# A change to a kernel

A Trainium2 kernel in raw Bass. Each change is traced through the code before it is run; then its result is given, and at the end why.

## The inputs

From the reference program:

~~~python
D_MODEL = 2048
BATCH = 1
SEQ = 256
DEPTH = 1
N_Q_HEADS = 16
N_KV_HEADS = 4
Q_GROUP = N_Q_HEADS // N_KV_HEADS
HEAD_DIM = 128
WINDOW = 128
BLOCK = 128
ATTN_WIDTH = N_Q_HEADS * HEAD_DIM
KV_WIDTH = N_KV_HEADS * HEAD_DIM
SSM_WIDTH = D_MODEL // 2
SSM_GROUP = 16
SSM_GROUPS = SSM_WIDTH // SSM_GROUP
SSM_STATE = 64
DT_MIN = 1e-3
DT_MAX = 1e-1
PEER_HEADS = 8
N_KEYS = 128
N_EXPERTS = N_KEYS * N_KEYS
PEER_QDIM = 256
PEER_HALF = PEER_QDIM // 2
PEER_TOPK = 16
PEER_TOKEN_BLOCK = 128
RMS_EPS = 1e-6
IN_WIDTH = ATTN_WIDTH + 2 * KV_WIDTH + SSM_WIDTH + 2 * D_MODEL
IN_SPLITS = (ATTN_WIDTH, ATTN_WIDTH + KV_WIDTH, ATTN_WIDTH + 2 * KV_WIDTH,
             ATTN_WIDTH + 2 * KV_WIDTH + SSM_WIDTH,
             ATTN_WIDTH + 2 * KV_WIDTH + SSM_WIDTH + D_MODEL)
DEPTH_2 = 2
N_MIXERS = 2
N_LAYERS_A = (DEPTH_2 + 1) // 2
N_LAYERS_B = DEPTH_2 // 2
DSA_PATTERNS = ((128, 1), (512, 4), (2048, 16))
DSA_GROUPS = len(DSA_PATTERNS)
DSA_HEADS = 16
DSA_HEAD_DIM = 128
def setup_inputs(seed=0):
    out = dict(first_inputs(seed))
    for name, value in second_inputs(seed + 1).items():
        if name != "x":
            out[name + "_2"] = value
    return out
def setup_inputs(seed=0):
    import zlib
    import numpy as np
    out = dict(_drawn_inputs(seed))
    spreads = {}
    factors = {'mix_norm_g': 4.53,
     'q_norm_g': 8.0,
     'k_norm_g': 8.0,
     'attn_sink': 5.259,
     'ssm_a_re': 8.0,
     'ssm_b_re': 3.217,
     'ssm_b_im': 3.179,
     'ssm_c_re': 3.21,
     'ssm_c_im': 3.207,
     'ffn_norm_g': 3.057,
     'mla_q_norm_2': 8.0,
     'mla_kv_norm_2': 8.0,
     'ln_g_2': 3.99,
     'ln_b_2': 3.876}
    for name, (base, spread) in spreads.items():
        noise = np.random.default_rng([zlib.crc32(name.encode()), seed]).standard_normal(out[name].shape)
        drawn = base * np.exp(spread * noise) if base else spread * noise
        out[name] = __import__('jax').numpy.asarray(drawn.astype(out[name].dtype))
    for name, factor in factors.items():
        out[name] = (out[name] * factor).astype(out[name].dtype)
    return out
~~~

## The kernel

This version passes the check below. Parts that the changes do not touch are left out, as marked.

~~~python
from contextlib import ExitStack
import numpy as np
import concourse.bass as bass
from concourse import mybir
F32 = mybir.dt.float32
F32R = mybir.dt.float32r
I32 = mybir.dt.int32
U32 = mybir.dt.uint32
ALU = mybir.AluOpType
ACT = mybir.ActivationFunctionType
AX_X = mybir.AxisListType.X
ds = bass.ds
P = 128
SEQ = 256
NT = SEQ // P
D = 2048
KT = D // P
NC = 512
PK = 2
PARTS = KT // PK
RING = 4
HEADS = 16
HD = 128
QUAD = NC // HD
# ... lines 25 to 38 left out
TOPK = 16
WINDOW = 128
NKEYS = 128
# ... lines 42 to 45 left out
ROPE_B = 64
RMS_EPS = 1e-6
# ... lines 48 to 65 left out
ROWS = 4
NVEC = 42
# ... lines 68 to 72 left out
        at, n = CONST[name]
# ... lines 74 to 88 left out
def after(n, lead=0):
    return n + 1 + lead
W_U, W_G, W_K, W_V, W_Q, W_GLU, W_O, W_OUT, W_PQ = 0, 2, 10, 11, 12, 16, 20, 24, 28
W_DSA = 32
# ... lines 93 to 113 stand in the diff
A_GLU, A_O, A_OUT = PARTS * (W_GLU - W_V), PARTS * (W_O - W_V), PARTS * (W_OUT - W_V)
A_END = A_OUT + PARTS * 4
# ... lines 116 to 137 left out
def a_place(u):
    return (u + PARTS // 2) % PARTS
# ... lines 140 to 148 left out
    for kind, h, n in order:
        other = {"up": "down", "down": "up"}[kind]
        ends = (kind, h) in (("down", 0), ("up", ROW_HEADS - 1))
        place = (other if ends and n % (2 * ROWS) >= ROWS else kind, n % ROWS)
# ... lines 153 to 158 left out
PAIR_SLABS = 5
# ... lines 160 to 169 left out
    cols = []
# ... lines 171 to 174 left out
        for kind, which in PAIR_ORDER:
# ... lines 176 to 198 left out
        half = 2 if p < 3 else 1
# ... lines 200 to 218 left out
        at = M_PART["z", i, PARTS - 1] + 2
# ... lines 220 to 230 left out
    for kind, i, u in M_ORDER:
# ... lines 232 to 242 left out
    at = 0
# ... lines 244 to 260 left out
        self.tensor, self.at, self.end = tensor, start, end
    def take(self, *shape):
        n = int(np.prod(shape))
        v = self.tensor[:, self.at:self.at + n]
        self.at += n
        assert self.at <= self.end, (self.at, self.end)
        if len(shape) > 1:
            names = " ".join("abcde"[:len(shape)])
            v = v.rearrange(f"p ({names}) -> p {names}", **dict(zip("abcde", shape)))
        return v
def program(nc, I, out, table, stream, wide, narrow, early, matrices):
    ctx = ExitStack()
    with ctx:
# ... lines 274 to 278 left out
        arena = ctx.enter_context(nc.sbuf_tensor("arena", [P, WIDTH], F32))
        w_hi = ctx.enter_context(nc.sbuf_tensor("weights_high", [P, RING, PK, NC], F32R))
        w_lo = ctx.enter_context(nc.sbuf_tensor("weights_low", [P, RING, PK, NC], F32R))
        XH = ctx.enter_context(nc.sbuf_tensor("input_high", [P, KT, SEQ], F32R))
        XL = ctx.enter_context(nc.sbuf_tensor("input_low", [P, KT, SEQ], F32R))
        PS = ctx.enter_context(nc.psum_tensor("products", [P, 8, NC], F32))
        TURN_BANK, SCORE_BANK, P_BANK, O_BANK = 4, 4, 6, 7
        KEY_BANKS = (6, 0, 0, 0)
        def sem(name):
            return ctx.enter_context(nc.semaphore(name))
        cols = Columns(arena, 0, WIDTH)
        const = cols.take(N_CONST)
        ring = cols.take(RING, PK, NC)
        X = cols.take(NT, D)
        early_in = cols.take(NVEC + PAIRS)
        vec = early_in[:, 0:NVEC]
        small = Columns(arena, cols.at, cols.at + 170)
        eps_rms, eps_ln, half_pi = small.take(1), small.take(1), small.take(1)
        full_sq, full_root, full_inv = small.take(NT), small.take(NT), small.take(NT)
        head_sq, head_root, head_inv = small.take(2 * QUAD), small.take(2 * QUAD), small.take(2 * QUAD)
# ... lines 299 to 312 left out
        cols = Columns(arena, phase, WIDTH)
# ... lines 314 to 327 left out
        QT = cols.take(2, QUAD, SEQ)
        PA = cols.take(2, NT, SEQ)
# ... lines 330 to 332 left out
        cols = Columns(arena, shared, WIDTH)
        BP = cols.take(UNITS, 2, CHUNK, 2, SSM_C)
        BT = cols.take(2, UNITS, P)
# ... lines 336 to 353 left out
        cos_t, sin_t = in_x.take(2, 4 * CHUNKS), in_x.take(2, 4 * CHUNKS)
# ... lines 355 to 361 stand in the diff
        QK = cols.take(QUAD, SEQ)
        KK = cols.take(QUAD, NKEYS)
        key_scores = cols.take(NT, QUAD, NKEYS)
# ... lines 365 to 367 left out
        top_v = cols.take(NT * QUAD, TOPK)
        top_i = cols.take(NT * QUAD, TOPK).bitcast(U32)
        top_f = cols.take(NT * QUAD, TOPK)
# ... lines 371 to 377 stand in the diff
        gate_e = cols.take(NT * 2, TOPK)
# ... lines 379 to 385 left out
        cols = Columns(arena, phase, WIDTH)
# ... lines 387 to 398 left out
        QKD = cols.take(2, NG, 2, SEQ)
        VD = cols.take(2, NG, NT, HD)
        ZD = cols.take(2, SEQ)
        PD = cols.take(NT, NG * SEQ)
# ... lines 403 to 407 left out
        cols = Columns(arena, second, WIDTH)
        kpe_rows = cols.take(NT, 2, ROPE_B)
        KPE = cols.take(2, SEQ)
        QM, QPM, KM = cols.take(2, 2, SEQ), cols.take(2, SEQ), cols.take(2, 2, SEQ)
        qpe_rows = cols.take(2, NT, 2, ROPE_B)
        VM = cols.take(2, NT, 2, HD)
        PM = cols.take(2, NT, SEQ)
        PTM = cols.take(2, 3 * P)
        assert cols.at <= ROUNDED
        cols = Columns(arena, ROUNDED, WIDTH)
        CH, CL = cols.take(2 * QR // P, SEQ), cols.take(2 * QR // P, SEQ)
        ZM = cols.take(HEADS, SEQ)
        cols = Columns(same, 0, WIDTH - ROUNDED)
        CHR, CLR = cols.take(2 * QR // P, SEQ), cols.take(2 * QR // P, SEQ)
# ... lines 422 to 424 left out
        w_hif = w_hi[:].rearrange("p s k n -> p s (k n)")
        w_lof = w_lo[:].rearrange("p s k n -> p s (k n)")
        ringf = ring.rearrange("p s k n -> p s (k n)")
        part_in = [sem(f"part_in{s}") for s in range(RING)]
        hi_made = sem("hi_made")
        lo_made = sem("lo_made")
        parts_used = sem("parts_used")
        turned_hi = sem("turned_hi")
        lhs_hi, lhs_lo = sem("lhs_hi"), sem("lhs_lo")
        evac = [sem("evac_even"), sem("evac_odd")]
        turn_ready = sem("turn_ready")
        turned = sem("turned")
        const_in, x_in, vec_in, sink_in = sem("const_in"), sem("x_in"), sem("vec_in"), sem("sink_in")
# ... lines 438 to 443 stand in the diff
        bias_ready, exp_done, p_ready = sem("bias_ready"), sem("exp_done"), sem("p_ready")
# ... lines 445 to 457 left out
        gain_in, keys_in = sem("gain_in"), sem("keys_in")
        key_scores_made, key_scores_in, tops_read = sem("key_scores_made"), sem("key_scores_in"), sem("tops_read")
        gate_args, gate_exps = sem("gate_args"), sem("gate_exps")
        h2_ready = sem("h2_ready")
# ... lines 462 to 473 left out
        def fill(sp, w, lead, sources, parts=range(PARTS)):
            for u in parts:
                if PARTS * w + u >= RING:
                    sp.wait_ge(lo_made, PARTS * w + u - RING + 1 + PARTS * lead)
                sp.dma_start(ring[:, u % RING, :, 0:sources[u].shape[-1]], sources[u]).then_inc(part_in[u % RING], 16)
        def parts_of(weights, col, width=NC):
            v = weights.rearrange("(s k p) n -> s p k n", k=PK, p=P)
            return [v[s, :, :, ds(col, width)] for s in range(v.shape[0])]
        def bank(b):
            return 2 * (b % 2)
        def split_hi(act, w, lead, parts, widths=FULL):
            for u in parts:
                act.wait_ge(part_in[u % RING], 16 * (PARTS // RING * w + u // RING + 1) + 16 * (PARTS // RING) * lead)
                if PARTS * w + u >= RING:
                    act.wait_ge(parts_used, PARTS * w + u - RING + 1 + PARTS * lead)
                at = slice(0, widths[u])
                nc.scalar.activation(w_hi[:, u % RING, :, at], ring[:, u % RING, :, at], ACT.Copy).then_inc(hi_made, 1)
# ... lines 491 to 493 left out
        def split_lo(eng, ops, w, lead, parts, widths=FULL):
            for u in parts:
                eng.wait_ge(hi_made, PARTS * w + u + 1 + PARTS * lead)
                at = slice(0, widths[u])
                ops.tensor_tensor(w_lo[:, u % RING, :, at], ring[:, u % RING, :, at],
                                  w_hi[:, u % RING, :, at].bitcast(F32), op=ALU.subtract).then_inc(lo_made, 1)
        def lhs_split_hi(act, src, pairs, to=0):
# ... lines 501 to 503 left out
        def lhs_split_lo(dve, first, src, n_pairs, to=0):
# ... lines 505 to 517 left out
        def turn_lo(dve, first, x, gain=None, pairs=range(KT // 2)):
# ... lines 519 to 550 left out
        def made(eng, w, lead=0, part=PARTS - 1):
            eng.wait_ge(parts_used, PARTS * w + part + 1 + PARTS * lead)
        def moved(eng, b, lead=0):
            eng.wait_ge(evac[b % 2], 2 * (b // 2) + 2 + lead)
        def turn(pe, x, lead, blocks, need=None):
            if x >= 2:
                pe.wait_ge(turned, (x - 1 if need is None else need) + lead)
                if blocks[0].shape[1] != P:
                    pe.sem_inc(apart["pe"], 1)
            at = 0
            for b in blocks:
                k, n = b.shape
                nt = nc.tensor.transpose(PS[0:n, TURN_BANK + x % 2, at:at + k], b, ident[0:k, 0:k])
                at += k
            nt.then_inc(turn_ready, 1)
# ... lines 566 to 570 left out
        def take_turn(act, x, lead, dst, gain=None):
            act.wait_ge(turn_ready, after(x, lead))
            b = TURN_BANK + x % 2
            for k in range(2):
                kw = {} if gain is None else {"scale": gain(k)}
                mv = nc.scalar.activation(dst[:, k], PS[:, b, k * SEQ:(k + 1) * SEQ], ACT.Copy, **kw)
            mv.then_inc(turned, 1)
# ... lines 578 to 584 left out
        def row_roots(act, src, scr, n):
            for t in range(NT):
                nc.scalar.activation(scr, src[:, t], ACT.Square, accum_out=full_sq[:, t:t + 1])
                act.drain()
            nc.scalar.activation(full_root, full_sq, ACT.Sqrt, scale=1.0 / n, bias=eps_rms).then_inc(roots, 1)
# ... lines 590 to 656 left out
        A_TURN_BANK, A_SCORE_BANK = 4, 5
        def a_part(pe, a):
            slab, u = W_V + a // PARTS, a % PARTS
            if a < A_GLU:
                product(pe, slab - W_V + B_V, 0, slab, 0, range(PARTS), part_range=[u])
            elif a < A_O:
# ... lines 663 to 665 left out
                else:
                    product(pe, b + 1, 0, slab, 0, range(PARTS // 2, PARTS), part_range=[u - PARTS // 2])
            else:
# ... lines 669 to 678 stand in the diff
                    pe.wait_ge(p_ready, after(H_A + h))
# ... lines 680 to 709 left out
            if j is not None:
# ... lines 711 to 713 left out
                pe.wait_ge(turned, after(X_K + j - 1))
# ... lines 715 to 718 left out
                nt.then_inc(turn_ready, 1)
            u = a_late_turn(a, A_OUT)
            if u is not None:
                pe.wait_ge(merged, 1 + u // 2 + 1)
                pe.wait_ge(score_read, 1 + HEADS)
# ... lines 724 to 733 stand in the diff
                    act.wait_ge(p_turned, 1 + after(h))
                    act.wait_ge(pv_made, 1 + max(h - 1, 0))
                    nc.scalar.activation(PTA[:, h % 2], PS[:, P_BANK], ACT.Copy).then_inc(pt_ready, 1)
                if k == 4:
                    act.wait_ge(pv_made, 1 + after(h))
                    nc.scalar.activation(YT[:, h], o_bank("A", h), ACT.Copy).then_inc(o_read, 1)
            j = a_turn(a)
            if j is not None:
# ... lines 742 to 744 left out
                act.wait_ge(turn_ready, after(X_K + j))
                if i >= 2:
                    act.wait_ge(score_made, QUAD * (i - 1))
                nc.scalar.activation(dst[:, 2 * u:2 * u + 2], PS[:, A_TURN_BANK].rearrange("p (k t) -> p k t", k=2), ACT.Copy,
                                     scale=gain).then_inc(turned, 1)
# ... lines 750 to 783 left out
            if 0 <= i < 4 and m == PARTS // 2:
                made(act, W_GLU + i, 0, PARTS // 2 - 1)
                wait_from(act, gated, i)
                nc.scalar.activation(gate_rows[:, 0], PS[:, bank(0):bank(0) + 2], ACT.Sigmoid).then_inc(evac[0], 2)
            u = a_late_turn(a, A_OUT)
            if u is not None:
                x, to = X_MER + u, 2 * a_place(u)
                made(act, W_O + 3, 0, u)
                act.wait_ge(turn_ready, after(x))
                for k in range(2):
                    mv = nc.scalar.activation(XH[:, to + k], PS[:, TURN_BANK + x % 2, k * SEQ:(k + 1) * SEQ], ACT.Copy)
# ... lines 795 to 811 stand in the diff
            i, m = divmod(a - 2 * PARTS, PARTS)
# ... lines 813 to 872 left out
            if u is not None:
                x, to = X_MER + u, 2 * a_place(u)
                dve.wait_ge(turned_hi, R_MER + u + 1)
                for k in range(2):
                    mv = nc.vector.tensor_tensor(XL[:, to + k], PS[:, TURN_BANK + x % 2, k * SEQ:(k + 1) * SEQ],
                                                 XH[:, to + k].bitcast(F32), op=ALU.subtract)
                mv.then_inc(turned, 1)
            i, m = divmod(a - A_OUT, PARTS)
            if 1 <= i <= 4 and m == 0:
# ... lines 882 to 884 left out
                made(dve, W_OUT + i - 1)
# ... lines 886 to 898 stand in the diff
            p, m = divmod(n, PAIR_PARTS)
# ... lines 900 to 903 left out
        D_TURN_BANK, D_SCORE_BANK = 4, 5
        D_BLOCKS = ((0, 0), (0, 1), (1, 1))
        def head_pe(pe, hh, k):
            p, head, buf = hh // 2, H_D + hh, hh % 2
            slab = B_DSA + PAIR_SLABS * p
# ... lines 909 to 978 left out
                nc.vector.tensor_tensor(YD[:, hh], o_bank("D", hh), ZD[:, buf], op=ALU.mult).then_inc(o_read, 1)
# ... lines 980 to 1105 left out
        def mla_emptied(eng, kind, i, so_far=2):
# ... lines 1107 to 1364 left out
        def rope(dve, src, dst, cos, sin, half, signal, amount, w=None):
# ... lines 1366 to 1478 left out
        CHOICES = 7
        CHOSEN = ((0, 0, 1), (0, 1, 2), (0, 2, 4), (1, 0, 4), (2, 0, 4), (3, 0, 4))
        def choose(dve, chosen, step):
            V = nc.vector
            r, m0, m1 = CHOSEN[chosen]
            m, ms = m1 - m0, slice(m0, m1)
            f4 = top_f.rearrange("p (m s) k -> p m s k", s=2)[:, ms]
            hv = hot.rearrange("p m (k a) -> p m k a", a=TOPK)[:, ms]
            lists = range(2 * m0, 2 * m1)
# ... lines 1488 to 1494 stand in the diff
            if step == 1:
                V.tensor_copy(top_f[:, 2 * m0:2 * m1], top_i[:, 2 * m0:2 * m1])
                v4 = top_v.rearrange("p (m s) k -> p m s k", s=2)[:, ms]
# ... lines 1498 to 1503 left out
            if step == 3:
# ... lines 1505 to 1507 left out
                V.tensor_scalar(half_i[:, 1, ms], best_i[:, ms], 15, None, ALU.bitwise_and)
                V.tensor_tensor(gate_e[:, ms], best_v[:, ms], best_v[:, ms, 0:1].to_broadcast([P, m, TOPK]), op=ALU.subtract)\
# ... lines 1510 to 1519 stand in the diff
                dve.drain()
                V.tensor_reduce(picked[:, s, ms], hv, AX_X, ALU.add)
                dve.drain()
            if step == 5:
# ... lines 1524 to 1526 left out
                V.tensor_copy(experts.rearrange("p r t h k -> p r (t h) k")[:, r, ms], index_f[:, ms]).then_inc(experts_ready, 1)
            if step == 6:
                dve.wait_ge(gate_exps, chosen + 1)
# ... lines 1530 to 1536 left out
        SUM_BANKS = (2, 3, 6, 7)
# ... lines 1538 to 1562 left out
        def dot_row(dve, h, n):
            t = h // 2 % 2
            row_here(dve, "down", h, n)
            row = row_place("down", h, n)
            nc.vector.scalar_tensor_tensor(out=row, in0=row, scalar=1.0, in1=h2[:, t],
                                           op0=ALU.mult, op1=ALU.mult, accum_out=acts[:, h % 2, n:n + 1])\
                .then_inc(down_used, 1)
            if n == TOPK - 1:
                dve.drain()
                nc.vector.memset(spare, 0.0).then_inc(dots_ready, 1)
# ... lines 1573 to 1575 left out
        def add_row(dve, h, n):
# ... lines 1577 to 1579 left out
            nc.vector.scalar_tensor_tensor(out=X[:, 1], in0=row_place("up", h, n), scalar=weights[:, h % 2, n:n + 1],
                                           in1=X[:, 1], op0=ALU.mult, op1=ALU.add).then_inc(up_added, 1)
# ... lines 1582 to 1590 left out
                a.then_inc(sums_read, 1)
        def sum_row(pe, h, n):
# ... lines 1593 to 1600 stand in the diff
            row = row_place("up", h, n)
            pe.wait_ge(diag_ready, d + 1)
            last = h % 2 and (n == TOPK - 1 or by_dve(h, n + 1) and n == TOPK - 2)
            for q in range(4):
                mm = nc.tensor.matmul(PS[:, SUM_BANKS[q]], diag[:, d % ROWS], row[:, q * NC:(q + 1) * NC],
                                      start=h % 2 == 0 and n == 0, stop=bool(last))
            mm.then_inc(up_used, 1)
# ... lines 1608 to 1610 left out
        def spread_weight(act, h, n):
# ... lines 1612 to 1614 left out
            if d >= ROWS:
                act.wait_ge(up_used, d - ROWS + 1)
# ... lines 1617 to 1623 stand in the diff
            else:
                pe.wait_ge(x2_ready, q + 1)
            turn(pe, X_DSA_IN + 4 * t + q, 0, [X[:, t, k * P:(k + 1) * P] for k in range(4 * q, 4 * q + 4)])
        def half_turn_act(act, t, q):
            x = X_DSA_IN + 4 * t + q
            act.wait_ge(turn_ready, after(x))
            if t == 0 and q == 0:
                made(act, W_PQ + 3)
            nc.scalar.activation(XH[:, 4 * q:4 * q + 4, t * P:(t + 1) * P],
                                 PS[:, TURN_BANK + x % 2].rearrange("p (k t) -> p k t", k=4), ACT.Copy).then_inc(turned_hi, 1)
# ... lines 1634 to 1642 left out
        def dsa_first(pe, u, t):
            pe.wait_ge(turned, after(X_DSA_IN + 4 * t + u // 2))
            product(pe, B_DSA, 0, W_DSA, 0, range(PARTS), part_range=[u], tiles=[t])
        def rows_pe(pe, h, n):
# ... lines 1647 to 1650 left out
                half_turn_pe(pe, 0, q)
# ... lines 1652 to 1664 stand in the diff
            if i == TOPK + 9:
                score_keys(pe, r)
# ... lines 1667 to 1673 stand in the diff
                    split_hi(act, W_PQ + r, 0, [RING + (i - 4) // 2])
# ... lines 1675 to 1678 left out
                if i in (TOPK + 5, TOPK + 7):
                    u = (i - TOPK - 5) // 2
# ... lines 1681 to 1694 stand in the diff
                rope_sines(act)
        def rows_dve(dve, h, n):
            if h == 0 and n % 2 and n // 2 < CHOICES:
# ... lines 1698 to 1705 stand in the diff
                    split_lo(dve, nc.vector, W_PQ + r, 0, [RING + (i - 6) // 2])
# ... lines 1707 to 1718 left out
        def query_part(pe, r, u):
# ... lines 1720 to 1734 stand in the diff
                                          QK[:, h, t * P:(t + 1) * P], KK[:, h], start=True, stop=True)
                mm.then_inc(key_scores_made, 1)
        def load_keys(act, r):
            for s, name in enumerate(("peer_sub_keys_1", "peer_sub_keys_2")):
# ... lines 1739 to 1747 stand in the diff
            made(act, W_PQ + r)
            b = B_PQ[r]
# ... lines 1750 to 1760 stand in the diff
            _, m0, m1 = CHOSEN[chosen]
            act.wait_ge(gate_args, chosen + 1)
            nc.scalar.activation(gate_e[:, m0:m1], gate_e[:, m0:m1], ACT.Exp).then_inc(gate_exps, 1)
        TURNS_HI, TURNS_LO, TURNS, DECAY = range(PARS)
        SSM_TURN_BANK, BU_BANK, TAP_BANK, Y_BANK = 4, 5, 6, 7
# ... lines 1766 to 2231 left out
        def _(sp):
# ... lines 2233 to 2257 left out
            with sp.Fori(0, 4) as i:
                fill(sp, W_O, i, parts_of(I["w_attn_o"][0], i * NC))
            sp.wait_ge(lhs_lo, L_AO + HEADS // 2)
# ... lines 2261 to 2268 stand in the diff
                                                         for u in range(PARTS)])
            do_parts = [parts_of(I["dsa_w_out_2"][0], i * NC) for i in range(4)]
# ... lines 2271 to 2274 left out
            sp.wait_ge(parts_used, M_FIRST + M_PART["ukv", MLA_PAIRS - 1, UP_PARTS - 1] + 1)
# ... lines 2276 to 2282 left out
        def _(pool):
            for started in from_one:
                pool.sem_inc(started, 1)
            def rounds(w, n):
                with pool.Fori(0, n) as i:
                    split_lo(pool, nc.gpsimd, w, i, range(PARTS))
# ... lines 2289 to 2293 left out
            for n in range(-PARTS, SSM_SLOTS):
                if n == 4:
                    pool.wait_ge(par_ready, 2)
# ... lines 2297 to 2305 stand in the diff
            pool.wait_ge(lo_made, PARTS * (W_DSA + 1))
            rounds(W_DSA + 1, QUADS * DSA_ROUNDS + 3)
# ... lines 2308 to 2310 left out
        def _(act):
# ... lines 2312 to 2315 left out
            act.dma_start(sinks[:, 1], I["attn_sink"].to_broadcast([P, HEADS])).then_inc(sink_in, 16)
# ... lines 2317 to 2337 left out
            act.dma_start(gain_all, I["ffn_norm_g"].to_broadcast([P, D])).then_inc(gain_in, 16)
# ... lines 2339 to 2360 stand in the diff
                gelu_head(act, h)
# ... lines 2362 to 2396 left out
        def _(dve):
# ... lines 2398 to 2410 left out
            dve.wait_ge(roots, 1)
            nc.vector.reciprocal(full_inv, full_root).then_inc(row_scales, 1)
# ... lines 2413 to 2417 left out
            for n in range(-PARTS, SSM_SLOTS):
                ssm_dve(dve, n)
                split_lo(dve, nc.vector, *ssm_part_of(n + RING))
# ... lines 2421 to 2443 stand in the diff
                weigh_head(dve, h)
# ... lines 2445 to 2471 left out
        def _(pe):
# ... lines 2473 to 2480 left out
            for n in range(-PARTS, SSM_SLOTS):
# ... lines 2482 to 2501 stand in the diff
                        sum_row(pe, h, n)
# ... lines 2503 to 2511 left out
            for n in range(RING, DSA_PARTS):
                slab, u = divmod(n, PARTS)
# ... lines 2514 to 2565 left out
~~~

## The check

Each version is built for the chip and then run in the instruction-level simulator with its race detector on. The run must end, and the outputs must be finite and agree with the reference within bounds. A version can fail by a data race, a semaphore race, a deadlock, NaN or inf, wrong values, a read of memory that it has not written, or a refusal by the build. The simulator fills memory that was never written with NaN and refuses most reads of bytes that still belong to an earlier tile.

## Change 1, to the kernel above

~~~diff
--- before.py
+++ after.py
@@ -93,21 +93,28 @@
 DSA_ROUNDS = 3 * NG + 1
 W_DO = W_DSA + QUADS * DSA_ROUNDS
 W_CQ = W_DO + 4
-B_U, B_G, B_K, B_V, B_Q, B_GLU, B_O, B_OUT, B_DSA = 0, 2, 10, 11, 12, 16, 24, 28, 38
-B_PQ = (32, 33, 34, 36)
+B_U, B_G, B_K, B_V, B_Q, B_GLU, B_O, B_OUT, B_DSA = 0, 2, 10, 11, 12, 16, 24, 28, 40
+B_PQ = (32, 34, 36, 38)
+HALF = NC // 2
+FIRST_K = 4
+FIRST_PARTS = KT // FIRST_K
 B_DO = B_DSA + QUADS * DSA_ROUNDS
 B_CQ = B_DO + 4
 B_TURNS = 4
 X_IN, X_U, X_B = 0, (8, 10), tuple(12 + B_TURNS * k for k in range(SSM_KT))
 X_K = 16 + B_TURNS * (SSM_KT - 1)
 X_Q, X_MER, X_H2, X_PQ = X_K + 2, X_K + 10, X_K + 18, X_K + 26
-X_DSA_IN = X_PQ + 3 * 4
+X_DSA_IN = X_PQ + 3 * 4 + 1
 X_DSA = X_DSA_IN + 8
 PAIR_TURNS = 7
 X_MLA_IN = X_DSA + HEADS // 2 * PAIR_TURNS
 X_CQ = X_MLA_IN + 8
 FULL = (NC,) * PARTS
 L_YS, L_AO, L_DO, L_MO = 0, 4, 12, 20
+def x_pq(r):
+    return X_PQ + 3 * r + (r > 0)
+def scores_of(r):
+    return 2 * r + 2 * (r > 0)
 R_IN, R_MER, R_H2, R_DSA, R_MLA, R_CQ = 0, 8, 16, 24, 32, 40
 H_A, H_D, H_M = 0, HEADS, 2 * HEADS
 S_A, S_D, S_M = 0, HEADS, HEADS + NG * HEADS
@@ -355,7 +362,7 @@
         cols = Columns(arena, phase, WIDTH)
         h2 = cols.take(NT, D)
         up_rows, down_rows = cols.take(ROWS, D), cols.take(ROWS, D)
-        gain_all = down_rows[:, ROWS - 1]
+        gain_all = up_rows[:, ROWS - 1]
         row_scratch = up_rows[:, 0]
         q_rows = cols.take(NT, NC)
         key_rows = q_rows.rearrange("p t (h k) -> p (t h) k", k=NKEYS)[:, 0:QUAD]
@@ -371,7 +378,6 @@
         best_v = cols.take(NT * 2, TOPK)
         best_i = cols.take(NT * 2, TOPK).bitcast(U32)
         half_i = cols.take(2, NT * 2, TOPK).bitcast(U32)
-        half_f = cols.take(2, NT * 2, TOPK)
         hot = pairs
         picked = cols.take(2, NT * 2, TOPK)
         index_f = cols.take(NT * 2, TOPK)
@@ -438,6 +444,8 @@
         ident_in, x_quarter_in = sem("ident_in"), [sem(f"x_quarter_in{q}") for q in range(4)]
         consts_set = sem("consts_set")
         roots = sem("roots")
+        first_root = sem("first_root")
+        first_query_made, first_rows = sem("first_query_made"), sem("first_rows")
         row_scales = sem("row_scales")
         head_roots = sem("head_roots")
         score_made, score_read = sem("score_made"), sem("score_read")
@@ -669,10 +677,27 @@
                 x0 = 2 * (a_place(u) - u)
                 if a < A_OUT:
                     product(pe, B_O + slab - W_O, 0, slab, 0, range(PARTS), L_AO, part_range=[u], x0=x0)
-                elif a < A_END:
+                else:
                     product(pe, B_OUT + slab - W_OUT, 0, slab, 0, range(PARTS), part_range=[u], x0=x0, turned_at=X_MER)
-                else:
-                    query_part(pe, slab - W_PQ, u)
+        def x1_turn_pe(pe, u):
+            moved(pe, B_OUT + u // 2)
+            turn(pe, X_H2 + u, 0, [X[:, t, k * P:(k + 1) * P] for k in (2 * u, 2 * u + 1) for t in range(NT)])
+        def x1_turn_act(act, u):
+            x, to = X_H2 + u, 2 * a_place(u)
+            made(act, W_OUT + 3, 0, u)
+            act.wait_ge(turn_ready, after(x))
+            for k in range(2):
+                mv = nc.scalar.activation(XH[:, to + k], PS[:, TURN_BANK + x % 2, k * SEQ:(k + 1) * SEQ], ACT.Copy,
+                                          scale=vec[:, 16 + 2 * u + k:17 + 2 * u + k])
+            mv.then_inc(turned_hi, 1)
+        def x1_turn_dve(dve, u):
+            x, to = X_H2 + u, 2 * a_place(u)
+            dve.wait_ge(turned_hi, R_H2 + u + 1)
+            for k in range(2):
+                mv = nc.vector.scalar_tensor_tensor(out=XL[:, to + k], in0=PS[:, TURN_BANK + x % 2, k * SEQ:(k + 1) * SEQ],
+                                                    scalar=vec[:, 16 + 2 * u + k:17 + 2 * u + k],
+                                                    in1=XH[:, to + k].bitcast(F32), op0=ALU.mult, op1=ALU.subtract)
+            mv.then_inc(turned, 1)
         def a_pe(pe, a):
             for h, k in a_heads(a):
                 if k == 3:
@@ -724,10 +749,7 @@
                 turn(pe, X_MER + u, 0, [GB[:, t, k * P:(k + 1) * P] for k in (2 * u, 2 * u + 1) for t in range(NT)])
             u = a_late_turn(a, A_END)
             if u is not None:
-                moved(pe, B_OUT + u // 2)
-                turn(pe, X_H2 + u, 0, [X[:, t, k * P:(k + 1) * P] for k in (2 * u, 2 * u + 1) for t in range(NT)])
-            if a == A_END + 3:
-                turn_keys(pe, 0)
+                x1_turn_pe(pe, u)
         def a_act(act, a):
             for h, k in a_heads(a):
                 if k == 3:
@@ -795,17 +817,16 @@
                 mv.then_inc(turned_hi, 1)
             u = a_late_turn(a, A_END)
             if u is not None:
-                x, to = X_H2 + u, 2 * a_place(u)
-                made(act, W_OUT + 3, 0, u)
-                act.wait_ge(turn_ready, after(x))
-                for k in range(2):
-                    mv = nc.scalar.activation(XH[:, to + k], PS[:, TURN_BANK + x % 2, k * SEQ:(k + 1) * SEQ], ACT.Copy,
-                                              scale=vec[:, 16 + 2 * u + k:17 + 2 * u + k])
-                mv.then_inc(turned_hi, 1)
-            if a == A_END + 3:
-                row_roots(act, X, row_scratch, D)
-                act.wait_ge(turned, after(X_H2 + 7))
-                take_keys(act, 0)
+                x1_turn_act(act, u)
+            t = a - (A_END - 1 - NT)
+            if t in range(NT):
+                moved(act, B_OUT + 2)
+                act.drain()
+                nc.scalar.activation(row_scratch[:, 0:3 * NC], X[:, t, 0:3 * NC], ACT.Square, accum_out=head_sq[:, t:t + 1])
+            if t == NT:
+                act.drain()
+                nc.scalar.activation(head_sq[:, 2:4], head_sq[:, 0:2], ACT.Copy, scale=1.0 / D, bias=RMS_EPS)
+                nc.scalar.activation(head_sq[:, 6:7], eps_rms, ACT.Sqrt)
         def a_dve(dve, a):
             if a == 0:
                 scale_heads(dve, B_K, 0, 0, ks_rows)
@@ -886,13 +907,137 @@
                 nc.vector.tensor_tensor(X[:, :, at], PS[:, bank(b):bank(b) + 2], X[:, :, at], op=ALU.add).then_inc(evac[b % 2], 2)
             u = a_late_turn(a, A_END)
             if u is not None:
-                x, to = X_H2 + u, 2 * a_place(u)
-                dve.wait_ge(turned_hi, R_H2 + u + 1)
-                for k in range(2):
-                    mv = nc.vector.scalar_tensor_tensor(out=XL[:, to + k], in0=PS[:, TURN_BANK + x % 2, k * SEQ:(k + 1) * SEQ],
-                                                        scalar=vec[:, 16 + 2 * u + k:17 + 2 * u + k],
-                                                        in1=XH[:, to + k].bitcast(F32), op0=ALU.mult, op1=ALU.subtract)
-                mv.then_inc(turned, 1)
+                x1_turn_dve(dve, u)
+        def first_part_pe(pe, u, tiles, ks=range(FIRST_K)):
+            half, j = divmod(u, FIRST_PARTS)
+            for k in ks:
+                if k % 2 == 0:
+                    pe.wait_ge(turned, after(X_H2 + 2 * j + k // 2))
+            pe.wait_ge(lo_made, PARTS * W_PQ + u + 1)
+            for k in ks:
+                n = FIRST_K * j + k
+                place = 2 * a_place(n // 2) + n % 2
+                at = slice(k * HALF, (k + 1) * HALF)
+                hi, lo = w_hif[:, u % RING, at], w_lof[:, u % RING, at]
+                for t in tiles:
+                    q = slice(t * P, (t + 1) * P)
+                    for m, (x, y) in enumerate(((XH, hi), (XL, hi), (XH, lo))):
+                        mm = nc.tensor.matmul(PS[:, t, half * HALF:(half + 1) * HALF], x[:, place, q], y,
+                                              start=n == 0 and m == 0, stop=n == KT - 1 and m == 2)
+            if NT - 1 in tiles and FIRST_K - 1 in ks:
+                mm.then_inc(parts_used, 1)
+            elif u == FIRST_PARTS - 1:
+                mm.then_inc(first_query_made, 1)
+        def first_turn_pe(pe, j):
+            pe.wait_ge(first_rows, j + 1)
+            blocks = [(t, k) for t, k in (((0, 0), (0, 1)), ((1, 0), (1, 1)), ((0, 2), (1, 2), (0, 3), (1, 3)))[j]]
+            turn(pe, X_PQ + 1 + j, 0, [q_rows[:, t, k * P:(k + 1) * P] for t, k in blocks])
+        def first_scores_pe(pe, j, tiles, lists):
+            pe.wait_ge(turned, after(X_PQ + 1 + j))
+            for t in tiles:
+                for h in lists:
+                    mm = nc.tensor.matmul(PS[:, KEY_BANKS[0] + t, h * NKEYS:(h + 1) * NKEYS],
+                                          QK[:, h, t * P:(t + 1) * P], KK[:, h], start=True, stop=True)
+                mm.then_inc(key_scores_made, 1)
+        def first_queries_pe(pe):
+            pe.wait_ge(evac[0], 2 * (B_PQ[0] // 2))
+            first_part_pe(pe, 0, [0])
+            for u in (6, 7):
+                x1_turn_pe(pe, u)
+            first_part_pe(pe, 1, [0])
+            first_part_pe(pe, 2, [0])
+            turn_keys(pe, 0)
+            first_part_pe(pe, 3, [0])
+            first_part_pe(pe, 0, [1], (0, 1))
+            first_turn_pe(pe, 0)
+            first_part_pe(pe, 0, [1], (2, 3))
+            first_scores_pe(pe, 0, [0], (0, 1))
+            for u in range(1, FIRST_PARTS):
+                first_part_pe(pe, u, [1])
+            first_turn_pe(pe, 1)
+            first_scores_pe(pe, 1, [1], (0, 1))
+            for u in range(FIRST_PARTS, PARTS):
+                first_part_pe(pe, u, range(NT))
+            first_turn_pe(pe, 2)
+            first_scores_pe(pe, 2, range(NT), (2, 3))
+        def first_rows_act(act, t, half):
+            at = slice(half * HALF, (half + 1) * HALF)
+            return nc.scalar.activation(q_rows[:, t, at], PS[:, t, at], ACT.Copy, scale=full_inv[:, t:t + 1])
+        def first_keys_act(act, t, lists):
+            act.wait_ge(key_scores_made, key_order.index((t, lists)) + 1)
+            nc.scalar.activation(key_scores[:, t, 2 * lists:2 * lists + 2].rearrange("p h k -> p (h k)"),
+                                 PS[:, KEY_BANKS[0] + t, lists * HALF:(lists + 1) * HALF], ACT.Copy).then_inc(key_scores_in, 1)
+        key_order = [(0, 0), (1, 0), (0, 1), (1, 1)]
+        def first_turn_act(act, t):
+            x = X_PQ + 1 + t
+            act.wait_ge(turn_ready, after(x))
+            nc.scalar.activation(QK[:, 0:2, t * P:(t + 1) * P],
+                                 PS[:, TURN_BANK + x % 2, 0:HALF].rearrange("p (k t) -> p k t", k=2), ACT.Copy).then_inc(turned, 1)
+        def first_queries_act(act):
+            for t in range(NT):
+                act.wait_ge(evac[1], 2 * ((B_OUT + 3) // 2) + t + 1)
+                act.drain()
+                nc.scalar.activation(row_scratch[:, 3 * NC:], X[:, t, 3 * NC:], ACT.Square, accum_out=head_sq[:, 4 + t:5 + t])
+                act.drain()
+                nc.scalar.activation(full_root[:, t:t + 1], head_sq[:, 4 + t:5 + t], ACT.Sqrt, scale=1.0 / D,
+                                     bias=head_sq[:, 2 + t:3 + t]).then_inc(roots if t else first_root, 1)
+            for u in (6, 7):
+                x1_turn_act(act, u)
+            act.wait_ge(turned, after(X_H2 + 7))
+            take_keys(act, 0)
+            act.wait_ge(first_query_made, 1)
+            act.wait_ge(row_scales, 2)
+            first_rows_act(act, 0, 0).then_inc(first_rows, 1)
+            first_turn_act(act, 0)
+            first_keys_act(act, 0, 0)
+            split_hi(act, W_PQ, 0, range(RING, RING + 3))
+            made(act, W_PQ, 0, FIRST_PARTS - 1)
+            act.wait_ge(row_scales, 3)
+            first_rows_act(act, 1, 0).then_inc(first_rows, 1)
+            split_hi(act, W_PQ, 0, [RING + 3])
+            first_turn_act(act, 1)
+            first_keys_act(act, 1, 0)
+            made(act, W_PQ)
+            first_rows_act(act, 0, 1).then_inc(evac[0], 1)
+            act.drain()
+            first_rows_act(act, 1, 1).then_inc(evac[0], 1)
+            act.drain()
+            act.sem_inc(first_rows, 1)
+            take_turn(act, X_PQ + 3, 0, QK[:, 2:4])
+            load_keys(act, 1)
+            for t in range(NT):
+                first_keys_act(act, t, 1)
+            split_hi(act, W_PQ + 1, 0, range(RING))
+        def first_queries_dve(dve):
+            at = slice(3 * NC, 4 * NC)
+            made(dve, W_OUT + 3)
+            for t in range(NT):
+                nc.vector.tensor_tensor(X[:, t, at], PS[:, bank(B_OUT + 3) + t], X[:, t, at], op=ALU.add)\
+                    .then_inc(evac[1], 1 + t * (B_DSA - B_OUT - 4))
+            for t in range(NT):
+                dve.wait_ge(roots if t else first_root, 2 if t else 1)
+                nc.vector.reciprocal(full_inv[:, t:t + 1], full_root[:, t:t + 1]).then_inc(row_scales, 1)
+            for u in (6, 7):
+                x1_turn_dve(dve, u)
+            dve.wait_ge(gain_in, 16)
+            normal_rows(dve, 0)
+            for step in range(CHOICES - 1):
+                choose(dve, 0, step)
+            dve.wait_ge(lo_made, PARTS * W_PQ + RING)
+            split_lo(dve, nc.vector, W_PQ, 0, range(RING, PARTS))
+            normal_rows(dve, 1).then_inc(h2_ready, 1)
+            dve.drain()
+            for n in range(3):
+                dot_row(dve, 0, n)
+            for step in range(CHOICES - 1):
+                choose(dve, 1, step)
+            for n in range(3, TOPK):
+                dot_row(dve, 0, n)
+            for chosen in range(2):
+                choose(dve, chosen, CHOICES - 1)
+        def normal_rows(dve, t):
+            return nc.vector.scalar_tensor_tensor(out=h2[:, t], in0=X[:, t], scalar=full_inv[:, t:t + 1], in1=gain_all,
+                                                  op0=ALU.mult, op1=ALU.mult)
         def hi_part(act, n):
             split_hi(act, n // PARTS, 0, [n % PARTS])
         def head_steps(n):
@@ -1488,7 +1633,7 @@
             dve.drain()
             if step < 2:
                 if step == 0:
-                    dve.wait_ge(key_scores_in, 2 * r + (m1 + 1) // 2)
+                    dve.wait_ge(key_scores_in, scores_of(r) + 2 if r else {1: 1, 2: 3, 4: 4}[m1])
                 ksf = key_scores.rearrange("p t h k -> p (t h) k")
                 klf = key_left.rearrange("p t h k -> p (t h) k")
                 top16(dve, step, lambda j: ksf[:, j], lambda j: klf[:, j], lambda j: top_v[:, j], lambda j: top_i[:, j], lists)
@@ -1510,10 +1655,7 @@
                     .then_inc(gate_args, 1)
             if step in (4, 5):
                 s = step - 4
-                if s == 0:
-                    V.tensor_copy(half_f[:, :, ms], half_i[:, :, ms])
-                    dve.drain()
-                V.tensor_tensor(hv, half_f[:, s, ms].unsqueeze(3).to_broadcast([P, m, TOPK, TOPK]),
+                V.tensor_tensor(hv, half_i[:, s, ms].unsqueeze(3).to_broadcast([P, m, TOPK, TOPK]),
                                 c("iota16").unsqueeze(1).unsqueeze(1).to_broadcast([P, m, TOPK, TOPK]), op=ALU.is_equal)
                 dve.drain()
                 V.tensor_tensor(hv, hv, f4[:, :, s].unsqueeze(2).to_broadcast([P, m, TOPK, TOPK]), op=ALU.mult)
@@ -1593,8 +1735,8 @@
             d = up_count(h, n)
             if h % 2 == 0 and n == 0:
                 if h == 0:
-                    moved(pe, B_PQ[1])
-                    pe.wait_ge(key_scores_in, 2)
+                    moved(pe, B_OUT + 3)
+                    pe.wait_ge(key_scores_in, scores_of(1))
                 else:
                     pe.wait_ge(sums_read, h // 2)
             row_here(pe, "up", h, n)
@@ -1617,7 +1759,7 @@
             nc.scalar.activation(diag[:, d % ROWS], ident, ACT.Copy, scale=weights[:, h % 2, n:n + 1]).then_inc(diag_ready, 1)
         def late_queries(h, n):
             r, k = h // 4, h % 4
-            return (r + 2, TOPK * (k - 1) + n) if r < 2 and k in (1, 2) else (None, None)
+            return (r + 1, TOPK * k + n) if r < 3 and k in (0, 1) else (None, None)
         def half_turn_pe(pe, t, q):
             if t == 0:
                 pe.wait_ge(sums_read, ROW_HEADS // 2 - 1)
@@ -1652,13 +1794,12 @@
             r, i = late_queries(h, n)
             if r is None:
                 return
-            x = X_PQ + 3 * r
             if i == 1:
                 turn_keys(pe, r)
             if i % 2 and 3 <= i < 3 + 2 * PARTS:
                 u = (i - 3) // 2
                 if u == 0:
-                    pe.wait_ge(key_scores_in, 2 * r)
+                    pe.wait_ge(key_scores_in, scores_of(r))
                 query_part(pe, r, u)
             if i in (TOPK + 4, TOPK + 6):
                 turn_queries(pe, r, (i - TOPK - 4) // 2)
@@ -1667,7 +1808,7 @@
         def rows_act(act, h, n):
             r, i = late_queries(h, n)
             if r is not None:
-                x = X_PQ + 3 * r
+                x = x_pq(r)
                 if i == 2:
                     take_keys(act, r)
                 if i in (4, 6, 8, 10):
@@ -1681,14 +1822,13 @@
                     take_turn(act, x + 1 + u, 0, QK[:, 2 * u:2 * u + 2])
                 if i == TOPK + 8 and r < 3:
                     load_keys(act, r + 1)
+                if i == TOPK + 11:
+                    take_key_scores(act, r)
             q = half_turns(h, n, 4)
             if q is not None:
                 half_turn_act(act, 0, q)
             if h == 0 and n == 9:
                 take_gates(act, 2)
-                take_key_scores(act, 1)
-            if h in (4, 8) and n == 2:
-                take_key_scores(act, h // 4 + 1)
             if h in (2, 6, 10) and n == 9:
                 take_gates(act, h // 4 + 3)
             if h == ROW_HEADS - 1 and n == 4:
@@ -1698,8 +1838,6 @@
                 choose(dve, 2, n // 2)
             r, i = late_queries(h, n)
             if r is not None:
-                if r == 2 and i == 0:
-                    dve.wait_ge(lo_made, PARTS * (W_PQ + r))
                 if i < RING:
                     split_lo(dve, nc.vector, W_PQ + r, 0, [i])
                 if i in (6, 8, 10, 12):
@@ -1720,15 +1858,13 @@
             product(pe, B_PQ[r], 0, W_PQ + r, 0, range(PARTS), part_range=[u], x0=2 * (a_place(u) - u), turned_at=None if r else X_H2)
         def turn_keys(pe, r):
             pe.wait_ge(keys_in, 32 * (r + 1))
-            turn(pe, X_PQ + 3 * r, 0, [key_rows[:, h] for h in range(QUAD)])
+            turn(pe, x_pq(r), 0, [key_rows[:, h] for h in range(QUAD)])
         def turn_queries(pe, r, u):
             if u == 0:
                 moved(pe, B_PQ[r])
-            turn(pe, X_PQ + 3 * r + 1 + u, 0, [q_rows[:, t, k * P:(k + 1) * P] for k in (2 * u, 2 * u + 1) for t in range(NT)])
+            turn(pe, x_pq(r) + 1 + u, 0, [q_rows[:, t, k * P:(k + 1) * P] for k in (2 * u, 2 * u + 1) for t in range(NT)])
         def score_keys(pe, r):
-            pe.wait_ge(turned, after(X_PQ + 3 * r + 2))
-            if r == 1:
-                pe.wait_ge(key_scores_in, 2)
+            pe.wait_ge(turned, after(x_pq(r) + 2))
             for t in range(NT):
                 for h in range(QUAD):
                     mm = nc.tensor.matmul(PS[:, KEY_BANKS[r] + t, h * NKEYS:(h + 1) * NKEYS],
@@ -1739,9 +1875,9 @@
                 act.dma_start(key_rows.rearrange("p (h s) d -> p s h d", s=2)[:, s],
                               I[name][0].rearrange("h k d -> k h d")[:, 2 * r:2 * r + 2]).then_inc(keys_in, 16)
         def take_keys(act, r):
-            x = X_PQ + 3 * r
+            x = x_pq(r)
             if r:
-                act.wait_ge(key_scores_made, 2 * r)
+                act.wait_ge(key_scores_made, scores_of(r))
             act.wait_ge(turn_ready, after(x))
             nc.scalar.activation(KK.rearrange("p h k -> p (h k)"), PS[:, TURN_BANK + x % 2], ACT.Copy).then_inc(turned, 1)
         def take_query_rows(act, r):
@@ -1750,11 +1886,11 @@
             act.wait_ge(h2_ready, 1)
             for t in range(NT):
                 q = nc.scalar.activation(q_rows[:, t], PS[:, bank(b) + t], ACT.Copy, scale=full_inv[:, t:t + 1])
-            q.then_inc(evac[b % 2], 6 if r == 1 else 2)
+            q.then_inc(evac[b % 2], 2)
         def take_key_scores(act, r):
             act.wait_ge(tops_read, r)
             for t in range(NT):
-                act.wait_ge(key_scores_made, 2 * r + t + 1)
+                act.wait_ge(key_scores_made, scores_of(r) + t + 1)
                 nc.scalar.activation(key_scores[:, t].rearrange("p h k -> p (h k)"), PS[:, KEY_BANKS[r] + t], ACT.Copy)\
                     .then_inc(key_scores_in, 1)
         def take_gates(act, chosen):
@@ -2261,8 +2397,14 @@
             sp.dma_start(X, I["x"][0].rearrange("(t p) d -> p t d", p=P)).then_inc(x_in, 16)
             with sp.Fori(0, 4) as i:
                 fill(sp, W_OUT, i, parts_of(I["w_out"][0], i * NC))
-            with sp.Fori(0, 4) as i:
-                fill(sp, W_PQ, i, parts_of(I["peer_w_query"][0], i * NC))
+            first = I["peer_w_query"][0].rearrange("(j k p) n -> j p k n", k=FIRST_K, p=P)
+            for u in range(PARTS):
+                half, j = divmod(u, FIRST_PARTS)
+                sp.wait_ge(lo_made, PARTS * W_PQ + u - RING + 1)
+                sp.dma_start(ringf[:, u % RING].rearrange("p (k n) -> p k n", k=FIRST_K),
+                             first[j, :, :, half * HALF:(half + 1) * HALF]).then_inc(part_in[u % RING], 16)
+            with sp.Fori(0, 3) as i:
+                fill(sp, W_PQ + 1, i, parts_of(I["peer_w_query"][0], i * NC + NC))
             with sp.Fori(0, QUADS) as i:
                 for r in range(DSA_ROUNDS):
                     fill(sp, W_DSA + r, DSA_ROUNDS * i, [stream[r, u, ds(i, 1)].rearrange("i p k n -> p (i k) n")
@@ -2297,9 +2439,11 @@
                 ssm_pool(pool, n)
             pool.wait_ge(lo_made, PARTS * W_V + RING)
             split_lo(pool, nc.gpsimd, W_V, 0, range(RING, PARTS))
-            rounds(W_Q, 4 * 4 + 2)
-            pool.wait_ge(h2_ready, 1)
+            rounds(W_Q, 4 * 4)
+            split_lo(pool, nc.gpsimd, W_PQ, 0, range(RING))
             for kind, h, n in ROW_ORDER:
+                if (kind, h, n) == ("down", 0, 2 * ROWS - 1):
+                    pool.wait_ge(h2_ready, 1)
                 if kind == "down" and n == 0 and (h < 3 or h % 4 == 0):
                     pool.wait_ge(experts_ready, h // 4 + 3 if h >= 4 else h + 1)
                 load_row(pool, kind, h, n)
@@ -2339,22 +2483,10 @@
             load_keys(act, 0)
             act.dma_start(pos_keep, I["positions_2"].rearrange("a (t p) -> p (a t)", p=P),
                           allow_slow_non_contiguous=True).then_inc(pos_in, 16)
-            for a in range(A_OUT + PARTS // 2, A_END + PARTS):
+            for a in range(A_OUT + PARTS // 2, A_END):
                 hi_part(act, PARTS * W_V + a + RING)
                 a_act(act, a)
-            for r in range(2):
-                if r:
-                    take_keys(act, r)
-                    split_hi(act, W_PQ + r + 1, 0, range(2, RING))
-                take_query_rows(act, r)
-                for u in range(2):
-                    take_turn(act, X_PQ + 3 * r + 1 + u, 0, QK[:, 2 * u:2 * u + 2])
-                load_keys(act, r + 1)
-                if r == 0:
-                    split_hi(act, W_PQ + 1, 0, range(RING, RING + 2))
-                    take_key_scores(act, 0)
-                    split_hi(act, W_PQ + 1, 0, range(RING + 2, PARTS))
-                    split_hi(act, W_PQ + 2, 0, range(2))
+            first_queries_act(act)
             for chosen in range(2):
                 take_gates(act, chosen)
             for h in range(ROW_HEADS):
@@ -2421,23 +2553,9 @@
                 if n < 0:
                     ssm_parameters(dve, 2 * PARTS + n)
             take_y(dve, SSM_KT - 1)
-            for a in range(A_END + PARTS):
+            for a in range(A_END):
                 a_dve(dve, a)
-            dve.wait_ge(roots, 2)
-            nc.vector.reciprocal(full_inv, full_root)
-            dve.drain()
-            dve.wait_ge(gain_in, 16)
-            for t in range(NT):
-                m = nc.vector.scalar_tensor_tensor(out=h2[:, t], in0=X[:, t], scalar=full_inv[:, t:t + 1], in1=gain_all,
-                                                   op0=ALU.mult, op1=ALU.mult)
-            m.then_inc(h2_ready, 1)
-            for chosen in range(2):
-                for step in range(CHOICES - 1):
-                    choose(dve, chosen, step)
-            for n in range(TOPK):
-                dot_row(dve, 0, n)
-            for chosen in range(2):
-                choose(dve, chosen, CHOICES - 1)
+            first_queries_dve(dve)
             for h in range(ROW_HEADS):
                 if h and h % 2 == 0:
                     add_sums(dve, h // 2 - 1)
@@ -2482,20 +2600,10 @@
                 w, u = ssm_part(n)
                 product(pe, w - W_U + B_U, 0, w, 0, range(PARTS), part_range=[u])
                 ssm_pe(pe, n)
-            for a in range(A_END + PARTS):
+            for a in range(A_END):
                 a_part(pe, a)
                 a_pe(pe, a)
-            query_part(pe, 1, 0)
-            for u in range(2):
-                turn_queries(pe, 0, u)
-            query_part(pe, 1, 1)
-            score_keys(pe, 0)
-            turn_keys(pe, 1)
-            for u in range(2, PARTS):
-                query_part(pe, 1, u)
-            for u in range(2):
-                turn_queries(pe, 1, u)
-            score_keys(pe, 1)
+            first_queries_pe(pe)
             for h in range(ROW_HEADS):
                 for n in range(TOPK):
                     if not by_dve(h, n):
~~~

### Trace

1. Hunks in order.
- Constants: B_PQ becomes (32,34,36,38), B_DSA 40. X_DSA_IN moves by one; x_pq and scores_of are new.
- gain_all moves from down_rows[3] to up_rows[3]; half_f is removed.
- New semaphores are first_root, first_query_made and first_rows.
- x1 turns become helpers. Loops stop at A_END, and turns 6 and 7 are issued by hand.
- a_act computes partial squares into head_sq early.
- first_queries_pe/act/dve use banks 0 and 1 (queries), 2 and 3 (the last additions into `X`), 4 and 5 (turns), 6 and 7 (scores).
- choose has new thresholds and reads half_i directly. late_queries covers r=1..3.
- SP loads W_PQ in half-width parts. Pool delays its h2_ready wait.
- The old straight-line tails go, with `dve.wait_ge(roots, 2)`, a whole reciprocal and a `dve.drain()`.

2. Do the evac counts meet their waits? After b=30, evac[0] is 32, which `pe.wait_ge(evac[0], 2 * (B_PQ[0] // 2))` wants. Query 0 adds 1+1, then r=1..3 add 2 each, giving 40, the value bank 40 needs after b=38. On the odd side evac[1] is 30; the two adds give 31, then 1+8 more, 40. The ACT waits of 31 and 32 and the PE wait of 32 are all reached. The counts agree.

3. Does the half-width accumulation lose bits? Parts 0..3 cover columns 0:256 and parts 4..7 cover 256:512 of banks 0 and 1. Each half starts once, at n==0. The second start clears bits across the bank, as the Trainium skill's PSUM page states, but by then the first half is complete and its data stays. Bank 1 is safe from an early second half: PE meets `first_turn_pe(pe, 1)`, needing first_rows 2, before part 4. That increment follows ACT's read of bank 1. For t=0, first_rows 1 precedes likewise.

4. Can the ring deadlock? Part 4's split_hi needs part 0 used, and `NT - 1 in tiles and FIRST_K - 1 in ks` signals that after ks (2,3) of tile 1. first_query_made comes from part 3, tile 0. ACT returns QK turn 0 before its split of part 4, so first_scores_pe(0) proceeds. DVE splits parts 4..7 after choosing list 0, which needs only key_scores_in 1; ACT supplies that before needing those parts. SP's wait on lo_made for parts 4..7 asks for Pool's parts 0..3. No cycle appears.

5. Score order: key_order is (0,0),(1,0),(0,1),(1,1). Choice 0 has m1=1 and needs one; choice 1 has m1=2, lists 2 and 3 of tile 0, and needs three; choice 2 needs all four. The map {1:1, 2:3, 4:4} matches. For r=1,2,3 scores_of gives 4,6,8. Bank 6's upper half is written only after turn X_PQ+3, which follows ACT's reads of both lower halves.

6. Gain row: (down,0,7) has n%8=7>=4, so it lands in up_rows[3]. Pool's wait on h2_ready stands before exactly that row, and h2_ready follows normal_rows(1). Row 4 lands on row_scratch, but experts_ready is downstream of the ACT squares. What the attention phase keeps in up_rows[3] when the gain DMA is issued lies in left-out lines, as does a_late_turn.

7. Operands: half_i is uint32 beside an fp32 iota. The Vector engine computes in fp32 and integer operands are converted, exact below 2^24; the values are at most 15. The Copy with scale and immediate bias is the ScalarE affine. The sqrt gets sum3/D+eps as a [P,1] bias plus sum1/D, which is the intended mean.

8. The ACT squares: accumulators go to head_sq 0,1,4,5, derived values to 2,3 and the warm-up result to 6, within eight columns. Drains stand before each reuse of row_scratch and each read of an accumulator.

9. What orders full_inv for normal_rows(0)? DVE issues `nc.vector.reciprocal(full_inv[:, t:t + 1], ...)` for t=0 and 1, then x1_turn_dve(6) and (7), then `dve.wait_ge(gain_in, 16)`, then `normal_rows(dve, 0)`, which reads `scalar=full_inv[:, t:t + 1]`. The removed code had `dve.drain()` in that position. The candidates to replace it are the waits between. turned_hi for u=6 comes from ACT, behind turn_ready from PE, behind evac[1]>=32, which DVE raised before the reciprocals. For u=7 PE also waits on turned for turn 5 only, again earlier. gain_in is an old DMA. None follows row_scales.

10. Does the queue close it? The Vector engine page says its pipeline flush does not make a same-engine read-after-write safe without a semaphore, and names a [P,1] scalar operand as the stale case. It also says one intervening DVE op removes it on silicon, and four stand here. So the chip's value is probably right; the order remains undeclared for a detector that follows semaphores and drains. The kernel drains dependent pairs elsewhere: in choose, before the squares at A_END-2 although other ACT work intervenes, and between normal_rows(1) and dot_row.

11. Other DVE reads: X[:,0]'s last quarter is written before the root waits, which ACT raises after waiting on evac[1], so it is ordered transitively. normal_rows(1) follows choose's drains. dot_row follows an explicit drain. Only normal_rows(0) is bare.

12. Late queries: r=1 runs in h=0,1, r=2 in 4,5, r=3 in 8,9, with scores taken at i=27, before gates at h=2,6,10. row_scales now reaches 3; any later waits on it are not printed.

13. Semaphores, ring and banks hold on the printed lines. The one bare dependence is full_inv from reciprocal to normal_rows(0), on every schedule. The forecast is a reported race there, tempered by the four instructions between.

Verdict before the run: it fails with a data race (chance of passing: 43 in 100).

### Result

The version failed with a data race.

~~~text
RaceCondition: Single-core race (core 0)
READ(arena) without proper synchronization with prior op WRITE(arena) which is DVE instruction #740, but this READ is only synchronized with DVE instructions through #739.
Prior Instruction I-9815 : DVE Reciprocal wait:S[first_root]>=1 out=[dt.float32@arena_set+9169:[[36824, 128], [1, 1]]] in=[dt.float32@arena_set+9167:[[36824, 128], [1, 1]]]  update:S[row_scales]++1
Current Instruction I-9825 : DVE TensorScalarPtr wait:S[gain_in]>=16 out=[dt.float32@arena_set+9266:[[36824, 128], [1, 2048]]] in=[dt.float32@arena_set+4992:[[36824, 128], [1, 2048]], dt.float32@arena_set+9169:[[36824, 128], [1, 1]], dt.float32@arena_set+19506:[[36824, 128], [1, 2048]]] op0=AluOpType.mult reverse0=False op1=AluOpType.mult reverse1=False apply_transpose=False is_tensor_scalar_addr=False is_scalar_tensor_tensor=True is_tensor_tensor_scan=False negate_second_output=False 
~~~

## Trying a fix

Step 9 found it: I-9815, DVE instruction #740, is the first `reciprocal`, and I-9825 is `normal_rows(dve, 0)` reading that column, +9169, as its scalar. Its order reaches only #739, since `gain_in` follows no reciprocal. The removed `dve.drain()` must return after both reciprocals.

~~~diff
--- before.py
+++ after.py
@@ -1020,4 +1020,5 @@
             for u in (6, 7):
                 x1_turn_dve(dve, u)
+            dve.drain()
             dve.wait_ge(gain_in, 16)
             normal_rows(dve, 0)
~~~

The drain completes both reciprocals and the last additions into `X` before `normal_rows(dve, 0)` reads them; `normal_rows(dve, 1)` comes later still. No semaphore count or space total changes, and the drain waits only for DVE work already issued, so it adds no cycle. The risk is a second fault that the early stop hid, in the new query schedule, the moved gain row or left-out lines. The printed counts favour a pass. Chance of passing: 71 in 100.

The patched version passed the check.

The pass confirms that the drain orders the read and that the simulator meets no second fault; it was not run on a chip. The patch cures the reported race. The first try's "must return after both reciprocals" is too strong: a wait for `row_scales` to reach 2 would also order the column read.

## Why change 1 failed

The rule, from the message and from the patched version's pass: the checker counts a same-engine read as ordered when a semaphore chain or a drain covers the write itself; instructions between the two do not count. Before the change, the `dve.drain()` after the whole `nc.vector.reciprocal(full_inv, full_root)` protected the read.

On a chip, not run: five DVE instructions stand between (the second reciprocal, two for each of the two turns). The Vector engine page measured a stale [P,1] scalar read with nothing between, removed by one intervening DVE op. So likely only the checker objects.

The trace in hindsight. The forecast was right, for the reported cause, and step 9 decided it. The four instructions of steps 10 and 13 are those after the second reciprocal. The reported pair is column 0 of `full_inv`, and between its reciprocal and `normal_rows(dve, 0)` stand five: the t=1 reciprocal and two for each x1 turn. The evac counts 32, 31, 32 and 40 hold on recount. The result settles step 10's doubt whether intervening instructions satisfy the detector: they do not. The patched version's pass supports steps 2 to 8 in the simulator, without testing any of them alone. Step 6's earlier contents of `up_rows[3]` and whether step 12's `row_scales` has later waits rested on left-out lines.

To carry over. When a straight-line block is split and its steps reordered, list each drain removed with the pair it ordered, and check that between the producer and the read there still stands a drain, or a wait whose semaphore chain covers the producer itself and not merely an earlier instruction of the same engine.
